# Expert phase: one SBUF buffer for the normed rows, a PSUM copy of them for the dot products, and a single output accumulator

A Trainium2 kernel in raw Bass, reviewed for correctness before it was run.

## The reference

~~~python
import functools
import jax, jax.numpy as jnp
from jax import lax
import numpy as np
D_MODEL = 1024
BATCH = 1
SEQ = 1024
DEPTH = 1
DEC_BATCH = 1
DEC_SEQ = 64
PAST_LEN = 512
CHUNK = 64
Q_BLOCK = 128
H_FOX = 8
HD_FOX = 64
D_FOX = H_FOX * HD_FOX
D_CONV = 512
CONV_WIDTH = 31
CONV_STATE = CONV_WIDTH - 1
H_MEM = 4
HD_MEM = 128
D_MEM = H_MEM * HD_MEM
N_MEM = 256
N_BRANCH = 3
PEER_HEADS = 8
PEER_NKEYS = 128
PEER_N = PEER_NKEYS * PEER_NKEYS
PEER_DK = 256
PEER_TOPK = 16
PEER_TOK_BLOCK = 128
EPS = 1e-6
OFF_Q = 0
OFF_K = OFF_Q + D_FOX
OFF_V = OFF_K + D_FOX
OFF_F = OFF_V + D_FOX
OFF_GLU = OFF_F + H_FOX
OFF_MQ = OFF_GLU + 2 * D_CONV
OFF_G = OFF_MQ + D_MEM
IN_COLS = OFF_G + N_BRANCH * D_MODEL
kernel_name = 'fox_conformer_memory_peer_stream_step'
def rmsnorm(x, w):
    xf = x.astype(jnp.float32)
    xf = xf * lax.rsqrt(jnp.mean(xf * xf, axis=-1, keepdims=True) + EPS)
    return (xf * w.astype(jnp.float32)).astype(x.dtype)
def layernorm(x, w, b):
    xf = x.astype(jnp.float32)
    mu = jnp.mean(xf, axis=-1, keepdims=True)
    xc = xf - mu
    var = jnp.mean(xc * xc, axis=-1, keepdims=True)
    out = xc * lax.rsqrt(var + EPS) * w.astype(jnp.float32) + b.astype(jnp.float32)
    return out.astype(x.dtype)
def project_in(x, norm_w, w_in, b_f):
    N, T = x.shape[:2]
    z = rmsnorm(x, norm_w) @ w_in
    q = z[..., OFF_Q:OFF_K].reshape(N, T, H_FOX, HD_FOX)
    k = z[..., OFF_K:OFF_V].reshape(N, T, H_FOX, HD_FOX)
    v = z[..., OFF_V:OFF_F].reshape(N, T, H_FOX, HD_FOX)
    logf = jax.nn.log_sigmoid((z[..., OFF_F:OFF_GLU] + b_f).astype(jnp.float32))
    glu = z[..., OFF_GLU:OFF_MQ]
    a = glu[..., :D_CONV] * jax.nn.sigmoid(glu[..., D_CONV:])
    mq = z[..., OFF_MQ:OFF_G].reshape(N, T, H_MEM, HD_MEM)
    gates = jax.nn.sigmoid(z[..., OFF_G:].reshape(N, T, N_BRANCH, D_MODEL))
    return q, k, v, logf, a, mq, gates
def fox_block(qb, k, v, q_term, k_term, q_pos, k_pos):
    s = jnp.einsum('nqhd,nkhd->nhqk', qb, k).astype(jnp.float32) * (HD_FOX ** -0.5)
    bias = jnp.swapaxes(q_term, 1, 2)[..., :, None] + jnp.swapaxes(k_term, 1, 2)[..., None, :]
    mask = k_pos[None, :] <= q_pos[:, None]
    s = jnp.where(mask, s + bias, -jnp.inf)
    p = jax.nn.softmax(s, axis=-1).astype(v.dtype)
    return jnp.einsum('nhqk,nkhd->nqhd', p, v)
def fox_prompt(q, k, v, logf):
    N, T = q.shape[:2]
    c = jnp.cumsum(logf, axis=1)
    nb = T // Q_BLOCK
    pos = jnp.arange(T)
    qb = jnp.swapaxes(q.reshape(N, nb, Q_BLOCK, H_FOX, HD_FOX), 0, 1)
    cb = jnp.swapaxes(c.reshape(N, nb, Q_BLOCK, H_FOX), 0, 1)
    pb = pos.reshape(nb, Q_BLOCK)
    out = lax.map(lambda blk: fox_block(blk[0], k, v, blk[1], -c, blk[2], pos), (qb, cb, pb))
    return jnp.swapaxes(out, 0, 1).reshape(N, T, H_FOX, HD_FOX)
def fox_sample(q, k, v, logf, ck, cv, clogf):
    P = ck.shape[1]
    S = q.shape[1]
    clogf = clogf.astype(jnp.float32)
    cnew = jnp.cumsum(logf, axis=1)
    suffix = lax.cumsum(clogf, axis=1, reverse=True) - clogf
    k_term = jnp.concatenate([suffix, -cnew], axis=1)
    keys = jnp.concatenate([ck.astype(k.dtype), k], axis=1)
    vals = jnp.concatenate([cv.astype(v.dtype), v], axis=1)
    return fox_block(q, keys, vals, cnew, k_term, P + jnp.arange(S), jnp.arange(P + S))
def conv_branch(a, hist, w_dw, b_dw, ln_w, ln_b, w_o):
    full = jnp.concatenate([hist.astype(a.dtype), a], axis=1)
    y = lax.conv_general_dilated(full, w_dw[:, None, :], window_strides=(1,), padding='VALID',
                                 dimension_numbers=('NWC', 'WIO', 'NWC'),
                                 feature_group_count=D_CONV) + b_dw
    y = jax.nn.silu(layernorm(y, ln_w, ln_b))
    return y @ w_o, full[:, -CONV_STATE:]
def mem_kv(mem, norm_w, w_kv, k_norm_w):
    N, M = mem.shape[:2]
    m = rmsnorm(mem, norm_w) @ w_kv
    mk = rmsnorm(m[..., :D_MEM].reshape(N, M, H_MEM, HD_MEM), k_norm_w)
    mv = m[..., D_MEM:].reshape(N, M, H_MEM, HD_MEM)
    return mk, mv
def mem_branch(mq, mk, mv, w_o):
    N, T = mq.shape[:2]
    s = jnp.einsum('nqhd,nkhd->nhqk', mq, mk.astype(mq.dtype)).astype(jnp.float32) * (HD_MEM ** -0.5)
    p = jax.nn.softmax(s, axis=-1).astype(mq.dtype)
    o = jnp.einsum('nhqk,nkhd->nqhd', p, mv.astype(mq.dtype))
    return o.reshape(N, T, D_MEM) @ w_o
def peer(h, w_q, keys1, keys2, u, v):
    N, T, D = h.shape
    n = N * T
    nb = -(-n // PEER_TOK_BLOCK)
    flat = jnp.pad(h.reshape(n, D), ((0, nb * PEER_TOK_BLOCK - n), (0, 0)))
    def block(xb):
        B = xb.shape[0]
        q = (xb @ w_q).reshape(B, PEER_HEADS, 2, PEER_DK // 2)
        s1 = jnp.einsum('bhd,hkd->bhk', q[:, :, 0], keys1).astype(jnp.float32)
        s2 = jnp.einsum('bhd,hkd->bhk', q[:, :, 1], keys2).astype(jnp.float32)
        v1, i1 = lax.top_k(s1, PEER_TOPK)
        v2, i2 = lax.top_k(s2, PEER_TOPK)
        cand = (v1[..., :, None] + v2[..., None, :]).reshape(B, PEER_HEADS, PEER_TOPK * PEER_TOPK)
        cidx = (i1[..., :, None] * PEER_NKEYS + i2[..., None, :]).reshape(B, PEER_HEADS, PEER_TOPK * PEER_TOPK)
        top, pos = lax.top_k(cand, PEER_TOPK)
        idx = jnp.take_along_axis(cidx, pos, axis=-1)
        g = jax.nn.softmax(top, axis=-1).astype(xb.dtype)
        ue = u[idx]
        ve = v[idx]
        act = jax.nn.gelu(jnp.einsum('bd,bhkd->bhk', xb, ue), approximate=False)
        return jnp.einsum('bhk,bhkd->bd', g * act, ve)
    out = lax.map(block, flat.reshape(nb, PEER_TOK_BLOCK, D))
    return out.reshape(nb * PEER_TOK_BLOCK, D)[:n].reshape(N, T, D)
def layer(x, conv_hist, mk, mv, fox_fn, w):
    N, T = x.shape[:2]
    q, k, v, logf, a, mq, gates = project_in(x, w['norm1'], w['w_in'], w['b_f'])
    q = rmsnorm(q, w['fox_qn'])
    k = rmsnorm(k, w['fox_kn'])
    o_fox = fox_fn(q, k, v, logf).reshape(N, T, D_FOX) @ w['w_fox_o']
    o_conv, conv_state = conv_branch(a, conv_hist, w['w_dw'], w['b_dw'], w['ln_w'], w['ln_b'], w['w_conv_o'])
    o_mem = mem_branch(rmsnorm(mq, w['mem_qn']), mk, mv, w['w_mem_o'])
    merged = gates[:, :, 0] * o_fox + gates[:, :, 1] * o_conv + gates[:, :, 2] * o_mem
    x = x + merged @ w['w_out']
    x = x + peer(rmsnorm(x, w['norm2']), w['pq'], w['pk1'], w['pk2'], w['pu'], w['pv'])
    return x, k, v, logf, conv_state
def setup_inputs(seed: int = 0) -> dict:
    key = jax.random.key(seed)
    ks = iter(jax.random.split(key, 40))
    def nrm(shape, scale):
        return jax.random.normal(next(ks), shape, jnp.float32) * scale
    def gain(shape):
        return 1.0 + nrm(shape, 0.05)
    L = DEPTH
    return {
        'x_prompt': nrm((BATCH, SEQ, D_MODEL), 1.0),
        'x_sample': nrm((DEC_BATCH, DEC_SEQ, D_MODEL), 1.0),
        'mem_prompt': nrm((BATCH, N_MEM, D_MODEL), 1.0),
        'cache_fox_k': nrm((L, DEC_BATCH, PAST_LEN, H_FOX, HD_FOX), 1.0),
        'cache_fox_v': nrm((L, DEC_BATCH, PAST_LEN, H_FOX, HD_FOX), 1.0),
        'cache_fox_logf': jax.nn.log_sigmoid(2.5 + nrm((L, DEC_BATCH, PAST_LEN, H_FOX), 0.5)),
        'cache_conv': nrm((L, DEC_BATCH, CONV_STATE, D_CONV), 0.5),
        'cache_mem_k': nrm((L, DEC_BATCH, N_MEM, H_MEM, HD_MEM), 1.0),
        'cache_mem_v': nrm((L, DEC_BATCH, N_MEM, H_MEM, HD_MEM), 1.0),
        'norm1_w': gain((L, D_MODEL)),
        'w_in': nrm((L, D_MODEL, IN_COLS), D_MODEL ** -0.5),
        'b_forget': 2.5 + nrm((L, H_FOX), 0.5),
        'fox_q_norm': gain((L, HD_FOX)),
        'fox_k_norm': gain((L, HD_FOX)),
        'w_fox_o': nrm((L, D_FOX, D_MODEL), D_FOX ** -0.5),
        'w_dw': nrm((L, CONV_WIDTH, D_CONV), CONV_WIDTH ** -0.5),
        'b_dw': nrm((L, D_CONV), 0.02),
        'conv_ln_w': gain((L, D_CONV)),
        'conv_ln_b': nrm((L, D_CONV), 0.02),
        'w_conv_o': nrm((L, D_CONV, D_MODEL), D_CONV ** -0.5),
        'mem_norm_w': gain((L, D_MODEL)),
        'w_mem_kv': nrm((L, D_MODEL, 2 * D_MEM), D_MODEL ** -0.5),
        'mem_q_norm': gain((L, HD_MEM)),
        'mem_k_norm': gain((L, HD_MEM)),
        'w_mem_o': nrm((L, D_MEM, D_MODEL), D_MEM ** -0.5),
        'w_out': nrm((L, D_MODEL, D_MODEL), D_MODEL ** -0.5),
        'norm2_w': gain((L, D_MODEL)),
        'peer_w_q': nrm((L, D_MODEL, PEER_HEADS * PEER_DK), D_MODEL ** -0.5),
        'peer_keys1': nrm((L, PEER_HEADS, PEER_NKEYS, PEER_DK // 2), (PEER_DK // 2) ** -0.5),
        'peer_keys2': nrm((L, PEER_HEADS, PEER_NKEYS, PEER_DK // 2), (PEER_DK // 2) ** -0.5),
        'peer_u': nrm((L, PEER_N, D_MODEL), D_MODEL ** -0.5),
        'peer_v': nrm((L, PEER_N, D_MODEL), 0.3),
    }
def reference(x_prompt, x_sample, mem_prompt, cache_fox_k, cache_fox_v, cache_fox_logf, cache_conv,
              cache_mem_k, cache_mem_v, norm1_w, w_in, b_forget, fox_q_norm, fox_k_norm, w_fox_o,
              w_dw, b_dw, conv_ln_w, conv_ln_b, w_conv_o, mem_norm_w, w_mem_kv, mem_q_norm, mem_k_norm,
              w_mem_o, w_out, norm2_w, peer_w_q, peer_keys1, peer_keys2, peer_u, peer_v):
    xp = x_prompt
    xs = x_sample
    pk, pv, pf, pc, pmk, pmv = [], [], [], [], [], []
    sk, sv, sf, sc = [], [], [], []
    for l in range(DEPTH):
        w = dict(norm1=norm1_w[l], w_in=w_in[l], b_f=b_forget[l], fox_qn=fox_q_norm[l], fox_kn=fox_k_norm[l],
                 w_fox_o=w_fox_o[l], w_dw=w_dw[l], b_dw=b_dw[l], ln_w=conv_ln_w[l], ln_b=conv_ln_b[l],
                 w_conv_o=w_conv_o[l], mem_qn=mem_q_norm[l], w_mem_o=w_mem_o[l], w_out=w_out[l],
                 norm2=norm2_w[l], pq=peer_w_q[l], pk1=peer_keys1[l], pk2=peer_keys2[l],
                 pu=peer_u[l], pv=peer_v[l])
        mk_p, mv_p = mem_kv(mem_prompt, mem_norm_w[l], w_mem_kv[l], mem_k_norm[l])
        hist0 = jnp.zeros((xp.shape[0], CONV_STATE, D_CONV), xp.dtype)
        xp, k_p, v_p, f_p, c_p = layer(xp, hist0, mk_p, mv_p, fox_prompt, w)
        pk.append(k_p); pv.append(v_p); pf.append(f_p); pc.append(c_p); pmk.append(mk_p); pmv.append(mv_p)
        fox_s = functools.partial(fox_sample, ck=cache_fox_k[l], cv=cache_fox_v[l], clogf=cache_fox_logf[l])
        xs, k_s, v_s, f_s, c_s = layer(xs, cache_conv[l], cache_mem_k[l], cache_mem_v[l], fox_s, w)
        sk.append(k_s); sv.append(v_s); sf.append(f_s); sc.append(c_s)
    return (xp, xs,
            jnp.stack(pk), jnp.stack(pv), jnp.stack(pf), jnp.stack(pc), jnp.stack(pmk), jnp.stack(pmv),
            jnp.stack(sk), jnp.stack(sv), jnp.stack(sf), jnp.stack(sc))
_drawn_inputs = setup_inputs
def setup_inputs(seed=0):
    import zlib
    import numpy as np
    out = dict(_drawn_inputs(seed))
    spreads = {}
    factors = {'cache_fox_logf': 21.532,
     'fox_q_norm': 4.113,
     'b_dw': 2.803,
     'conv_ln_b': 4.258,
     'mem_q_norm': 7.335}
    for name, (base, spread) in spreads.items():
        noise = np.random.default_rng([zlib.crc32(name.encode()), seed]).standard_normal(out[name].shape)
        drawn = base * np.exp(spread * noise) if base else spread * noise
        out[name] = __import__('jax').numpy.asarray(drawn.astype(out[name].dtype))
    for name, factor in factors.items():
        out[name] = (out[name] * factor).astype(out[name].dtype)
    return out
~~~

## The kernel before

This version passed the check below.

Parts that the change does not touch are left out, as marked.

~~~python
from contextlib import ExitStack
import concourse.bass as bass
from concourse import mybir
F32 = mybir.dt.float32
F32R = mybir.dt.float32r
U32 = mybir.dt.uint32
ALU = mybir.AluOpType
ACT = mybir.ActivationFunctionType
AX = mybir.AxisListType.X
P = 128
D = 1024
KC = D // P
SEQ = 1024
NT = SEQ // P
SAM = 64
SAMPLE = NT
PAST = 512
TOK = SEQ + P
HF, DF = 8, 64
HM, DM = 4, 128
NMEM = 256
DC = 512
CT = DC // P
CW = 31
HIST = CW - 1
NH, NK, TOPK = 8, 128, 16
EPS = 1e-6
MASKED = -1e30
LOWEST = -3.4e38
C_GLU = 3 * HF * DF + HF
C_MQ = C_GLU + 2 * DC
C_G = C_MQ + HM * DM
GATES = 3 * D
S0 = 1
BANK = 512
CONV_OUT = SEQ + HIST + SAM
# ... lines 37 to 73 left out
class Phase:
# ... lines 75 to 82 left out
    def sb(self, name, shape, dt=F32):
        return self.stack.enter_context(self.nc.sbuf_tensor(f"{self.tag}_{name}", shape, dt))
    def banks(self, name, n):
        return self.stack.enter_context(self.nc.psum_tensor(f"{self.tag}_{name}_ps", [P, n, BANK], F32))
    def sem(self, name, start=S0):
        sem = self.nc.alloc_semaphore(name=f"{self.tag}_{name}")
# ... lines 89 to 91 left out
    def start(self):
# ... lines 93 to 95 left out
        self.nc.all_engine_barrier()
    def sems(self, name, n, start=S0):
        return [self.sem(f"{name}{i}", start) for i in range(n)]
class Weights:
# ... lines 100 to 113 left out
def constants(nc, io, scr, c):
    with Phase(nc, "const") as p:
# ... lines 116 to 121 left out
        with nc.Block() as block:
            @block.sync
            def _(sp):
                for at, name, n in ((V_NORM1, "norm1_w", 8), (V_MEMNORM, "mem_norm_w", 8), (V_LNW, "conv_ln_w", 4),
                                    (V_LNB, "conv_ln_b", 4), (V_BDW, "b_dw", 4)):
                    sp.dma_start(rows[at:at + n, :], io[name][0].rearrange("(n p) -> n p", p=P)).then_inc(loaded, 16)
                sp.dma_start(dw[:], io["w_dw"][0]).then_inc(loaded, 16)
                sp.dma_start(hist[:], io["cache_conv"][0, 0]).then_inc(loaded, 16)
                sp.wait_ge(loaded, S0 + 7 * 16)
            @block.gpsimd
            def _(pool):
                pool.memset(c.ident[:], 0.0).then_inc(zeroed, 1)
                pool.memset(c.causal[:], 0.0).then_inc(zeroed, 1)
                pool.wait_ge(zeroed, S0 + 2)
# ... lines 136 to 140 left out
            def _(pe):
                pe.wait_ge(loaded, S0 + 7 * 16)
                pe.wait_ge(made, S0 + 1)
                pe.transpose(ps[:, 0, 0:V_ROWS], rows[:], c.ident[0:V_ROWS, 0:V_ROWS]).then_inc(turned, 1)
                for j in range(CT):
                    pe.transpose(ps[:, 1, j * CW:(j + 1) * CW], dw[:, j * P:(j + 1) * P], c.ident[0:CW, 0:CW]).then_inc(turned, 1)
                    pe.transpose(ps[:, 2, j * HIST:(j + 1) * HIST], hist[:, j * P:(j + 1) * P],
                                 c.ident[0:HIST, 0:HIST]).then_inc(turned, 1)
            @block.vector
            def _(dve):
# ... lines 151 to 158 left out
class Chunk:
    def __init__(self, name, kind, bank, src, width, head=0, gain=None, rows_out=None, turn=None, turned_out=None):
        self.name, self.kind, self.bank, self.src, self.width = name, kind, bank, src, width
        self.head, self.gain, self.rows_out, self.turn, self.turned_out = head, gain, rows_out, turn, turned_out
def project(nc, c, tag, x_tile, vec0, w, chunks, tiles, xT_out=None, forget=None, a_cols=None, ahead=None):
    with Phase(nc, tag) as p:
# ... lines 165 to 203 left out
        with nc.Block() as block:
            @block.sync
            def _(sp):
                sp.dma_start(x[0][:], x_tile(Tile(0, 0))).then_inc(s_x[0], 16)
                for ch in norms:
                    sp.dma_start(gains[ch.name][:], ch.gain.partition_broadcast(P)).then_inc(s_gain, 16)
                w.load(sp)
                if ahead is not None:
                    ahead.load(sp, 3)
                def load(T):
                    n = SAM if T.sample else P
                    sp.wait_ge(s_xturn[T.b], S0 + T.u)
                    sp.dma_start(x[T.b][0:n, :], x_tile(T)).then_inc(s_x[T.b], 16)
                def emit(T):
                    n = SAM if T.sample else P
# ... lines 219 to 238 left out
            def _(act):
                def square(T):
                    act.wait_ge(s_x[T.b], S0 + 16 * (T.u + 1))
                    if T.sample:
                        act.wait_ge(s_zero, S0 + 1)
                    act.wait_ge(s_rx, S0 + T.n)
                    act.wait_ge(s_ssx, S0 + T.n)
                    act.activation(junk[:], x[T.b][:], ACT.Square, accum_out=ssx[:]).then_inc(s_ssx, 1)
                    act.wait_ge(s_ssx, S0 + T.n + 1)
                    act.wait_ge(s_xn, S0 + T.n)
# ... lines 249 to 258 left out
                def emit(T):
                    if not T.last:
                        square(T.next())
                    for k, ch in enumerate(chunks):
                        if ch.kind == "norm":
                            act.wait_ge(s_chunk[T.b], S0 + n_chunks * T.u + k + 1)
                            act.wait_ge(s_ss, S0 + n_norms * T.n + norms.index(ch))
                            act.activation(squares[ch.name][:], pC[:, ch.bank, :], ACT.Square).then_inc(s_sq, 1)
                            act.wait_ge(s_ss, S0 + n_norms * T.n + norms.index(ch) + 1)
                            act.wait_ge(s_z1, S0 + n_norms * T.n + norms.index(ch))
# ... lines 269 to 319 left out
            def _(dve):
                def norm_x(T):
                    dve.wait_ge(s_rx, S0 + T.n + 1)
                    dve.wait_ge(s_x[T.b], S0 + 16 * (T.u + 1))
                    dve.reciprocal(rx[:], rx[:]).then_inc(s_rxi, 1)
                    dve.wait_ge(s_rxi, S0 + T.n + 1)
                    dve.tensor_scalar(x[T.b][:], x[T.b][:], rx[:, 0:1], None, ALU.mult).then_inc(s_xn, 1)
                def emit(T):
                    n = T.n
                    if not T.last:
                        N = T.next()
# ... lines 331 to 335 left out
                    for k, ch in enumerate(chunks):
                        if ch.kind == "norm":
                            m = norms.index(ch)
                            H = BANK // ch.head
                            heads = lambda ap: ap.rearrange("p (h d) -> p h d", d=ch.head)
                            dve.wait_ge(s_sq, S0 + n_norms * n + m + 1)
                            dve.wait_ge(s_rs, S0 + n_norms * n + m)
                            dve.tensor_reduce(sums[ch.name][:], heads(squares[ch.name][:]), AX, ALU.add).then_inc(s_ss, 1)
                            dve.wait_ge(s_rs, S0 + n_norms * n + m + 1)
                            dve.reciprocal(scales[ch.name][:], scales[ch.name][:]).then_inc(s_rsi, 1)
# ... lines 346 to 355 left out
                            dve.tensor_tensor(heads(rows[ch.name][:]), heads(rows[ch.name][:]),
                                              gains[ch.name][:].unsqueeze(1).broadcast_to([P, H, ch.head]),
                                              ALU.mult).then_inc(s_rows[ch.name], 1)
                        elif ch.kind == "copy":
                            dve.wait_ge(s_chunk[T.b], S0 + n_chunks * T.u + k + 1)
# ... lines 361 to 364 left out
                        elif ch.kind == "glu_gate":
# ... lines 366 to 368 left out
                            dve.wait_ge(s_turn["ga"], S0 + n)
                            dve.tensor_tensor(rows["ga"][:], pC[:, a.bank, :], rows[ch.name][:], ALU.mult).then_inc(s_rows["ga"], 1)
                            dve.wait_ge(s_rows["ga"], S0 + n + 1)
                            dve.sem_inc(s_free[a.bank], 1)
                            dve.sem_inc(s_free[ch.bank], 1)
                        elif ch.kind == "forget":
# ... lines 375 to 377 left out
                            dve.sem_inc(s_free[ch.bank], 1)
                dve.wait_ge(s_gain, S0 + 16 * n_norms)
                norm_x(Tile(0, 0))
                tiles(dve, emit)
def decay(nc, io, scr, c, ahead):
    NC = PAST // P
    with Phase(nc, "decay") as p:
# ... lines 385 to 407 left out
        with nc.Block() as block:
# ... lines 409 to 476 left out
            def _(dve):
# ... lines 478 to 497 left out
                s.link(dve.tensor_scalar(key_row[:, 0:SEQ], cum[:, 0:SEQ], -float(DF) ** 0.5, None, ALU.mult))
                dve.tensor_scalar(key_row[:, SEQ + PAST:], cum[:, SEQ:TOK], -float(DF) ** 0.5, None, ALU.mult).then_inc(rows_ready, 1)
def gates_and_conv(nc, io, scr, c, w):
    NG, TILES = GATES // BANK, NT + 1
    X_RING = 3
    raw, ready = w.buf["gates"], w.ready["gates"]
    with Phase(nc, "gates") as p:
# ... lines 505 to 527 left out
        with nc.Block() as block:
            @block.sync
            def _(sp):
                for t in range(TILES):
                    if t >= X_RING:
                        sp.wait_ge(s_xl, S0 + t - X_RING + 1)
                    sp.dma_start(x[t % X_RING][:].rearrange("p k n -> p (k n)"), scr["xT"][t]).then_inc(s_x[t % X_RING], 16)
                def chunk(n, b, i, last=False):
                    if not last:
# ... lines 537 to 539 left out
                    def store(t, bank, u):
                        sp.wait_ge(s_sig, S0 + TILES * n + t + 3)
                        sp.dma_start(scr["gates"][t, :, bass.ds(n * BANK, BANK)], g[:, bank, :]).then_inc(s_out[bank], 16)
                    over_tiles(sp, store)
                with sp.Fori(0, NG // 2 - 1) as i:
# ... lines 545 to 581 left out
            def _(act):
# ... lines 583 to 586 left out
                for t in range(TILES):
                    act.wait_ge(s_x[t % X_RING], S0 + 16 * (t // X_RING + 1))
                    copy(xh[:, t], x[t % X_RING][:]).then_inc(s_xh, 1)
                with act.Fori(0, NG // 2) as i:
# ... lines 591 to 620 left out
SLOTS = 3
def attention(nc, c, tag, heads, K, dh, q_cols, k_cols, v_tiles, units, loads, out, ahead=None):
    scale = float(dh) ** -0.5
    U = len(units)
    n_groups = sum(len(u.groups) for u in units)
    assert 2 * U % SLOTS == 0 and max(len(u.groups) for u in units) <= 2
    with Phase(nc, tag) as p:
# ... lines 628 to 634 left out
        S = [p.banks(f"scores{b}", 2) for b in range(SLOTS)]
        T = p.banks("turned", 1)
        O = p.banks("out", 1)
# ... lines 638 to 661 left out
        with nc.Block() as block:
            @block.tensor
            def _(pe):
                def score_bank(i, a, k):
# ... lines 666 to 679 left out
                    if last:
                        ins.then_inc(s_scores[a.slot], 1)
                def scores(i, a):
                    for k in range(2):
                        score_bank(i, a, k * BANK)
# ... lines 685 to 733 left out
            def _(act):
                def exps(i, a):
# ... lines 736 to 739 left out
                    act.activation(probs[s][0:u.rows, 0:u.keys],
                                   S[s][0:u.rows, :, :].rearrange("p a n -> p (a n)")[:, 0:u.keys], ACT.Exp,
                                   bias=bias[0:u.rows, s:s + 1], scale=scale, accum_out=total[0:u.rows, s:s + 1]).then_inc(s_exp[s], 1)
                def rest(i, a, ahead):
                    keep(act, lambda dst, src: act.activation(dst, src, ACT.Copy), a, 0)
# ... lines 745 to 748 left out
            def _(dve):
                def maxes(i, a):
# ... lines 751 to 755 left out
                    dve.wait_ge(s_exp[s], S0 + a.before)
                    dve.tensor_scalar(bias[0:u.rows, s:s + 1], top[0:u.rows, s:s + 1], -scale, None, ALU.mult).then_inc(s_bias[s], 1)
                def rest(i, a, ahead):
                    u, s = a.unit, a.slot
# ... lines 760 to 763 left out
                    dve.wait_ge(s_o[s], S0 + a.before)
                    dve.reciprocal(inv[0:u.rows, s:s + 1], total[0:u.rows, s:s + 1]).then_inc(s_inv[s], 1)
                    dve.wait_ge(s_inv[s], S0 + a.before + 1)
                    dve.wait_ge(s_pv[s], S0 + a.before + 1)
# ... lines 768 to 808 left out
def memory_attention(nc, io, scr, c, ahead):
    M = NMEM // P
# ... lines 811 to 819 left out
def merge(nc, io, scr, c, w, ahead):
    BK = DC // P
    with Phase(nc, "merge") as p:
# ... lines 823 to 836 left out
        PRODS = 6
        p.start()
        with nc.Block() as block:
# ... lines 840 to 868 left out
            def _(pe):
                def turn_branches(T):
# ... lines 871 to 878 left out
                    for j in range(CT):
                        ins = pe.transpose(pY[0:n, 0, j * P:(j + 1) * P], y[T.b][:, j, 0:n], c.ident[:])
                    ins.then_inc(s_y, 1)
                def emit(T):
                    n, N = (SAM if T.sample else P), T.n
# ... lines 884 to 931 left out
            def _(dve):
                def norm_y(T):
                    n, N = (SAM if T.sample else P), T.n
                    dve.wait_ge(s_y, S0 + N + 1)
                    dve.wait_ge(s_std, S0 + N)
                    dve.bn_stats(stats[0:n, :], pY[0:n, 0, :]).then_inc(s_ln, 1)
# ... lines 938 to 946 left out
                def emit(T):
# ... lines 948 to 951 left out
                    for br, (g_at, use) in enumerate(((0, 0), (2, 1), (1, 2))):
                        for h in range(2):
# ... lines 954 to 962 left out
                            if br:
                                dve.tensor_tensor(m[b][0:n, cols], m[b][0:n, cols], part[0:n, cols], ALU.add).then_inc(s_gate, 1)
                                step = step + 1
                                dve.wait_ge(s_gate, S0 + step)
# ... lines 967 to 971 left out
U_RING, V_RING = 8, 8
GROUP = 4
COLS = 32
DIAGS = 6
HEADS_AHEAD = 4
V_LAG = 6
STEPS = NH * TOPK * NT + NH * TOPK // 2
HEADS = NH * (NT + 1)
ROUTE, SCORES_READ = 23, 6
def tile_of(n):
    return min(n // (NH * TOPK), SAMPLE)
def head_of(n):
# ... lines 984 to 987 left out
def head_end(H):
    return TOPK * (H + 1) if H < NH * NT else NH * TOPK * NT + TOPK // 2 * (H - NH * NT + 1)
def tile_end(t):
    return head_end(NH * (t + 1) - 1)
def experts(nc, io, scr, c, w):
    with Phase(nc, "peer") as p:
        wq, w_out = w.buf["w_q"], w.buf["w_out"]
        keysT = p.sb("keys_T", [P, 2 * NH, NK])
        u = [p.sb(f"u_rows{k}", [P, D]) for k in range(U_RING)]
        v = [p.sb(f"v_rows{k}", [P, D]) for k in range(V_RING)]
        h2 = [p.sb(f"h2_{b}", [P, D]) for b in range(2)]
        x2 = [p.sb(f"x2_{b}", [P, D]) for b in range(2)]
        mT, gain, h2T = p.sb("merged_T", [P, KC, P]), p.sb("norm2_gain", [P, D]), p.sb("h2_T", [P, KC, P])
        ss, root, inv = p.sb("x2_sum", [P, 1]), p.sb("x2_root", [P, 1]), p.sb("x2_scale", [P, 1])
        idx = p.sb("expert_idx", [P, HEADS_AHEAD, TOPK], U32)
        g = p.sb("expert_gate", [P, HEADS_AHEAD, TOPK])
        twins = p.sb("twin_identity", [P, SAM])
        twin_idx = p.sb("twin_idx", [P, HEADS_AHEAD, TOPK // 2], U32)
        twin_g = p.sb("twin_gate", [P, HEADS_AHEAD, TOPK // 2])
        dots, gl, wt = (p.sb(n, [P, COLS]) for n in ("dots", "gelu", "weights"))
        diag = [p.sb(f"diag{k}", [P, P]) for k in range(DIAGS)]
        qs, qT = p.sb("q", [P, 2 * NK]), p.sb("q_T", [P, 2, P])
        top, topi, topf = p.sb("side_top", [P, 2, TOPK]), p.sb("side_idx", [P, 2, TOPK], U32), p.sb("side_idx_f", [P, 2, TOPK])
        hot = p.sb("one_hot", [P, 2 * TOPK * TOPK])
        cand, crest = hot[:, 0:TOPK * TOPK], hot[:, TOPK * TOPK:]
        rep = cand.rearrange("p (s k) -> p s k", s=2)
        best, pos = p.sb("best", [P, TOPK]), p.sb("best_pos", [P, TOPK], U32)
        split, splitf = p.sb("pos_split", [P, 2, TOPK], U32), p.sb("pos_split_f", [P, 2, TOPK])
        pick = p.sb("picked", [P, 2 * TOPK])
        iota = p.sb("iota", [P, TOPK])
        ebias, ex, esum, einv = p.sb("exp_bias", [P, 1]), p.sb("exps", [P, TOPK]), p.sb("exp_sum", [P, 1]), p.sb("exp_scale", [P, 1])
        acc, pQ, pS, pH = p.banks("acc", 4), p.banks("q", 1), p.banks("scores", 1), p.banks("h2_T", 2)
        s_keys, s_kturn, s_kkeep, s_iota = (p.sem(n) for n in ("keys_in_sbuf", "keys_turned", "keysT_kept", "iota"))
        s_u, s_v = p.sems("u_gathered", U_RING, start=0), p.sems("v_gathered", V_RING, start=0)
        s_dot, s_sum, s_diag = p.sem("dots"), p.sem("sums"), p.sem("diagonals")
        s_gelu, s_wt = p.sem("gelu"), p.sem("weights")
        s_h2, s_hturn, s_hT = (p.sem(n) for n in ("h2_normed", "h2_turned", "h2T_kept"))
        s_m, s_x, s_gain = p.sems("merged_in_sbuf", 2), p.sems("x_in_sbuf", 2), p.sem("gain_in_sbuf")
        s_mturn, s_mT, s_outp = p.sem("merged_turned"), p.sem("mergedT_kept"), p.sem("out_projected")
        s_sq, s_root, s_inv = p.sem("x2_squares"), p.sem("x2_root"), p.sem("x2_scale")
        s_x2, s_y, s_yout = (p.sem(n) for n in ("x2_summed", "y_rows", "y_stored"))
        s_q, s_qk, s_qt, s_qtk, s_sc = (p.sem(n) for n in ("q", "q_kept", "q_turned", "qT_kept", "side_scores"))
        s_route, s_eb, s_ex, s_done, s_inve, s_gate = (p.sem(n) for n in ("route_step", "exp_bias", "exps", "routed", "exp_scale", "gates"))
        s_twins, s_tidx, s_tg = p.sem("twins"), p.sem("twin_idx"), p.sem("twin_gates")
        x_p = io["x_prompt"][0].rearrange("(t p) d -> t p d", p=P)
        y_p = io["y_prompt"][0].rearrange("(t p) d -> t p d", p=P)
        p.start()
        with nc.Block() as block:
            @block.sync
            def _(sp):
                for s, name in enumerate(("peer_keys1", "peer_keys2")):
                    sp.dma_start(u[s][:].rearrange("p (h d) -> p h d", h=NH), io[name][0].rearrange("h k d -> k h d")).then_inc(s_keys, 16)
                sp.dma_start(h2[0][:], scr["m"][0]).then_inc(s_m[0], 16)
                w.load(sp)
                sp.dma_start(gain[:], io["norm2_w"][0].partition_broadcast(P)).then_inc(s_gain, 16)
                def load_x(t):
                    halves = [io["x_sample"][0]] * 2 if t == SAMPLE else [x_p[t, 0:SAM, :], x_p[t, SAM:P, :]]
                    for k, half in enumerate(halves):
                        sp.dma_start(x2[t % 2][k * SAM:(k + 1) * SAM, :], half).then_inc(s_x[t % 2], 16)
                load_x(0)
                sp.dma_start(h2[1][:], scr["m"][1]).then_inc(s_m[1], 16)
                load_x(1)
                for t in range(1, NT):
                    sp.wait_ge(s_dot, S0 + tile_end(t - 1))
                    sp.dma_start(h2[(t + 1) % 2][:], scr["m"][t + 1]).then_inc(s_m[(t + 1) % 2], 16)
                    sp.wait_ge(s_y, S0 + t)
                    sp.dma_start(y_p[t - 1], x2[(t - 1) % 2][:]).then_inc(s_yout, 16)
                    sp.wait_ge(s_yout, S0 + 16 * t)
                    load_x(t + 1)
                sp.wait_ge(s_y, S0 + NT)
                sp.dma_start(y_p[NT - 1], x2[(NT - 1) % 2][:]).then_inc(s_yout, 16)
                sp.wait_ge(s_y, S0 + NT + 1)
                sp.dma_start(io["y_sample"][0], x2[SAMPLE % 2][0:SAM, :]).then_inc(s_yout, 16)
                sp.wait_ge(s_yout, S0 + 16 * (NT + 1))
            @block.gpsimd
            def _(pool):
# ... lines 1064 to 1069 left out
                for n in range(STEPS + V_LAG):
                    if n < STEPS:
# ... lines 1072 to 1077 left out
                        if n >= U_RING:
                            pool.wait_ge(s_dot, S0 + n - U_RING + 1)
                        pool.indirect_dma_start(u[n % U_RING][:], None, io["peer_u"][0],
                                                bass.IndirectOffsetOnAxis(ap=rows_of(n), axis=0)).then_inc(s_u[n % U_RING], 16)
                    m = n - V_LAG
                    if m >= 0:
                        if m >= V_RING:
                            pool.wait_ge(s_sum, S0 + m - V_RING + 1)
                        pool.indirect_dma_start(v[m % V_RING][:], None, io["peer_v"][0],
                                                bass.IndirectOffsetOnAxis(ap=rows_of(m), axis=0)).then_inc(s_v[m % V_RING], 16)
            @block.tensor
            def _(pe):
# ... lines 1090 to 1092 left out
                    if h >= 2:
                        pe.wait_ge(s_kkeep, S0 + h - 1)
                    for s in range(2):
                        ins = pe.transpose(pH[:, h % 2, s * P:(s + 1) * P], u[s][:, h * P:(h + 1) * P], c.ident[:])
                    ins.then_inc(s_kturn, 1)
                pe.wait_ge(s_kkeep, S0 + NH)
                for n in w.parts:
                    pe.wait_ge(w.ready[n], S0 + 16 * w.pieces)
                def turn_merged(t):
                    pe.wait_ge(s_m[t % 2], S0 + 16 * (t // 2 + 1))
                    pe.wait_ge(s_hT, S0 + t)
                    for k in range(KC):
                        ins = pe.transpose(pH[:, k // 4, (k % 4) * P:(k % 4 + 1) * P], h2[t % 2][:, k * P:(k + 1) * P], c.ident[:])
                    ins.then_inc(s_mturn, 1)
                def project_out(t, i):
                    if i == 0:
                        pe.wait_ge(s_mT, S0 + t + 1)
                    h, k = i // KC, i % KC
                    ins = pe.matmul(pH[:, h, :], mT[:, k, :], w_out[:, k, h * BANK:(h + 1) * BANK], start=(k == 0), stop=(k == KC - 1))
                    if i == 2 * KC - 1:
                        ins.then_inc(s_outp, 1)
                def turn_h2(t):
                    pe.wait_ge(s_h2, S0 + t + 1)
                    for k in range(KC):
                        ins = pe.transpose(pH[:, k // 4, (k % 4) * P:(k % 4 + 1) * P], h2[t % 2][:, k * P:(k + 1) * P], c.ident[:])
                    ins.then_inc(s_hturn, 1)
                def query(R):
                    pe.wait_ge(s_hT, S0 + R // NH + 1)
                    pe.wait_ge(s_qk, S0 + R)
                    for k in range(KC):
                        ins = pe.matmul(pQ[:, 0, 0:2 * NK], h2T[:, k, :], wq[:, k, R % NH * 2 * NK:(R % NH + 1) * 2 * NK],
                                        start=(k == 0), stop=(k == KC - 1))
                    ins.then_inc(s_q, 1)
                def turn_query(R):
# ... lines 1127 to 1146 left out
                for n in range(STEPS):
# ... lines 1148 to 1155 left out
                        elif step == (11 if t < SAMPLE else 8):
                            score(H + 3)
                    if t < SAMPLE:
                        if at == 2:
                            turn_merged(t + 1)
                        elif 8 <= at < 8 + 4 * KC and at % 2 == 0:
                            project_out(t + 1, (at - 8) // 2)
                        elif at == 3 * TOPK + 14:
                            turn_h2(t + 1)
                    if n == (tile_end(t - 1) if t else 0) and t >= 2:
                        pe.wait_ge(s_y, S0 + t - 1)
                    rows = SAM if t == SAMPLE else P
                    pe.wait_ge(s_diag, S0 + n + 1)
                    pe.wait_ge(s_v[n % V_RING], 16 * (n // V_RING + 1))
                    for h in range(2):
                        ins = pe.matmul(acc[0:rows, 2 * (t % 2) + h, :], diag[n % DIAGS][:, 0:rows], v[n % V_RING][:, h * BANK:(h + 1) * BANK],
                                        start=(at == 0), stop=(n == tile_end(t) - 1), skip_group_check=True)
                    ins.then_inc(s_sum, 1)
            @block.scalar
            def _(act):
                for h in range(NH):
                    act.wait_ge(s_kturn, S0 + h + 1)
                    act.activation(keysT[:, 2 * h:2 * h + 2, :], pH[:, h % 2, 0:2 * P].rearrange("p (s k) -> p s k", s=2), ACT.Copy)\
                       .then_inc(s_kkeep, 1)
                act.wait_ge(s_twins, S0 + 1)
                def keep_merged(t):
                    act.wait_ge(s_mturn, S0 + t + 1)
                    act.activation(mT[:], pH[:].rearrange("p a (k t) -> p (a k) t", t=P), ACT.Copy).then_inc(s_mT, 1)
                def square(t):
                    act.wait_ge(s_x2, S0 + t + 1)
                    act.wait_ge(s_inv, S0 + t)
                    act.activation(h2[t % 2][:], x2[t % 2][:], ACT.Square, accum_out=ss[:]).then_inc(s_sq, 1)
                    act.wait_ge(s_sq, S0 + t + 1)
                    act.activation(root[:], ss[:], ACT.Sqrt, scale=1.0 / D, bias=c.eps[:, 0:1]).then_inc(s_root, 1)
                def keep_h2(t):
                    act.wait_ge(s_hturn, S0 + t + 1)
                    act.wait_ge(s_q, S0 + NH * t)
                    act.activation(h2T[:], pH[:].rearrange("p a (k t) -> p (a k) t", t=P), ACT.Copy).then_inc(s_hT, 1)
                def keep_query(R):
                    act.wait_ge(s_q, S0 + R + 1)
                    act.wait_ge(s_qt, S0 + R)
                    act.activation(qs[:], pQ[:, 0, 0:2 * NK], ACT.Copy).then_inc(s_qk, 1)
                def keep_turned(R):
                    act.wait_ge(s_qt, S0 + R + 1)
                    act.wait_ge(s_sc, S0 + R)
                    act.activation(qT[:], pQ[:, 0, 2 * P:4 * P].rearrange("p (s t) -> p s t", s=2), ACT.Copy).then_inc(s_qtk, 1)
                def exps(R):
                    act.wait_ge(s_eb, S0 + R + 1)
                    act.wait_ge(s_gate, S0 + R)
                    act.activation(ex[:], best[:], ACT.Exp, bias=ebias[:, 0:1], accum_out=esum[:]).then_inc(s_ex, 1)
                def diagonals(G):
                    act.wait_ge(s_wt, S0 + G + 1)
                    for n in range(GROUP * G, GROUP * (G + 1)):
                        if n >= DIAGS:
                            act.wait_ge(s_sum, S0 + n - DIAGS + 1)
                        rows = SAM if tile_of(n) == SAMPLE else P
                        act.activation(diag[n % DIAGS][:, 0:rows], twins[:] if rows == SAM else c.ident[:], ACT.Copy,
                                       scale=wt[:, n % COLS:n % COLS + 1]).then_inc(s_diag, 1)
                def gelu(G):
                    cols = slice(GROUP * G % COLS, GROUP * G % COLS + GROUP)
                    act.wait_ge(s_dot, S0 + GROUP * (G + 1))
                    act.activation(gl[:, cols], dots[:, cols], ACT.Gelu).then_inc(s_gelu, 1)
                keep_merged(0)
# ... lines 1219 to 1258 left out
            def _(dve):
                dve.wait_ge(s_iota, S0 + 1)
                dve.tensor_tensor(twins[:], c.ident[:, 0:SAM], c.ident[:, SAM:P], ALU.add).then_inc(s_twins, 1)
                s = Chain(dve, s_route)
                sides = [pS[:, 0, i * NK:(i + 1) * NK] for i in range(2)]
                pairs = lambda ap: ap.rearrange("p (m a) -> p m a", a=TOPK)
                def route(R, piece):
# ... lines 1266 to 1296 left out
                    elif piece == 8:
                        s.wait()
                        s.step(dve.max(best[:, 8:16], crest))
                        s.wait()
                        dve.tensor_scalar(ebias[:], best[:, 0:1], -1.0, None, ALU.mult).then_inc(s_eb, 1)
                    elif piece == 9:
                        s.wait()
# ... lines 1304 to 1322 left out
                    elif piece == 15:
                        s.wait()
                        if R >= HEADS_AHEAD:
                            dve.wait_ge(s_sum, S0 + head_end(R - HEADS_AHEAD))
                        dve.scalar_tensor_tensor(idx[:, a, :], pick[:, 0:TOPK], float(NK), pick[:, TOPK:], ALU.mult, ALU.add).then_inc(s_done, 1)
                        assert s.taken == ROUTE * (R + 1), s.taken
                        if R >= NH * NT:
# ... lines 1330 to 1335 left out
                def gate(R):
# ... lines 1337 to 1339 left out
                    dve.wait_ge(s_inve, S0 + R + 1)
                    dve.tensor_scalar(g[:, a, :], ex[:], einv[:, 0:1], None, ALU.mult).then_inc(s_gate, 1)
                    if R >= NH * NT:
                        dve.wait_ge(s_gate, S0 + R + 1)
                        halves(twin_g[:, a, :], g[:, a, :], s_tg)
                def residual(t):
                    dve.wait_ge(s_x[t % 2], S0 + 32 * (t // 2 + 1))
                    dve.wait_ge(s_outp, S0 + t + 1)
                    dve.tensor_tensor(x2[t % 2][:], pH[:].rearrange("p a n -> p (a n)"), x2[t % 2][:], ALU.add).then_inc(s_x2, 1)
                def normed(t):
                    dve.wait_ge(s_root, S0 + t + 1)
                    dve.reciprocal(inv[:], root[:]).then_inc(s_inv, 1)
                    dve.wait_ge(s_inv, S0 + t + 1)
                    dve.scalar_tensor_tensor(h2[t % 2][:], x2[t % 2][:], inv[:, 0:1], gain[:], ALU.mult, ALU.mult).then_inc(s_h2, 1)
                def total(t):
                    rows = SAM if t == SAMPLE else P
                    dve.wait_ge(s_sum, S0 + tile_end(t))
                    dve.tensor_tensor(x2[t % 2][0:rows, :], acc[0:rows, 2 * (t % 2):2 * (t % 2) + 2, :].rearrange("p a n -> p (a n)"),
                                      x2[t % 2][0:rows, :], ALU.add).then_inc(s_y, 1)
                def dot(n):
                    dve.wait_ge(s_u[n % U_RING], 16 * (n // U_RING + 1))
                    dve.tensor_tensor_reduce(u[n % U_RING][:], u[n % U_RING][:], h2[tile_of(n) % 2][:], 1.0, 0.0, ALU.mult, ALU.add,
                                             dots[:, n % COLS:n % COLS + 1]).then_inc(s_dot, 1)
                def weights(G):
                    H, j = head_of(GROUP * G)
                    cols = slice(GROUP * G % COLS, GROUP * G % COLS + GROUP)
                    if j == 0:
                        if H >= NH * NT:
                            dve.wait_ge(s_tg, S0 + 2 * (H - NH * NT + 1))
                        else:
                            dve.wait_ge(s_gate, S0 + H + 1)
                    gates = (twin_g if H >= NH * NT else g)[:, H % HEADS_AHEAD, j:j + GROUP]
                    dve.wait_ge(s_gelu, S0 + G + 1)
                    dve.tensor_tensor(wt[:, cols], gl[:, cols], gates, ALU.mult).then_inc(s_wt, 1)
                dve.wait_ge(s_gain, S0 + 16)
                residual(0)
                normed(0)
                for R in range(2):
                    for piece in range(16):
                        route(R, piece)
                gate(0)
                for n in range(STEPS):
                    t, (H, j) = tile_of(n), head_of(n)
                    h = H - NH * t
                    dot(n)
                    if n % GROUP == 1 and n > GROUP:
                        weights(n // GROUP - 1)
                    if t < SAMPLE:
                        route(H + 2, j)
                        if j == 8:
                            gate(H + 1)
                        if (h, j) == (2, 14):
                            residual(t + 1)
                        elif (h, j) == (3, 6):
                            normed(t + 1)
                    else:
                        if H + 2 < HEADS:
                            route(H + 2, 2 * j)
                            route(H + 2, 2 * j + 1)
                        if j == 4 and H + 1 < HEADS:
                            gate(H + 1)
                    if t and n == tile_end(t - 1) + 12:
                        total(t - 1)
                weights(STEPS // GROUP - 1)
                total(SAMPLE)
OUTS = (("y_prompt", (1, SEQ, D)), ("y_sample", (1, SAM, D)),
        ("fox_k_prompt", (1, 1, SEQ, HF, DF)), ("fox_v_prompt", (1, 1, SEQ, HF, DF)), ("fox_logf_prompt", (1, 1, SEQ, HF)),
        ("conv_prompt", (1, 1, HIST, DC)),
        ("mem_k_prompt", (1, 1, NMEM, HM, DM)), ("mem_v_prompt", (1, 1, NMEM, HM, DM)),
        ("fox_k_sample", (1, 1, SAM, HF, DF)), ("fox_v_sample", (1, 1, SAM, HF, DF)), ("fox_logf_sample", (1, 1, SAM, HF)),
        ("conv_sample", (1, 1, HIST, DC)))
class Constants:
    pass
def build(nc, io, phases=99):
    scr = {name: nc.dram_tensor(f"scr_{name}", shape, F32).ap() for name, shape in (
# ... lines 1415 to 1418 left out
    with ExitStack() as stack:
        c = Constants()
        c.ident = stack.enter_context(nc.sbuf_tensor("identity", [P, P], F32))
        c.vec = stack.enter_context(nc.sbuf_tensor("feature_vectors", [P, V_ROWS], F32))
        c.causal = stack.enter_context(nc.sbuf_tensor("causal_mask", [P, P], F32))
        c.eps = stack.enter_context(nc.sbuf_tensor("eps", [P, 1], F32))
# ... lines 1425 to 1436 left out
def front(nc, io, scr, c, phases):
    with ExitStack() as stack:
        c.aT = stack.enter_context(nc.sbuf_tensor("conv_input_T", [P, CT, 2 * HIST + SEQ + SAM], F32))
        c.dw = stack.enter_context(nc.sbuf_tensor("conv_taps", [P, CT, CW], F32))
        c.forget = stack.enter_context(nc.sbuf_tensor("forget_logits", [P, NT + 1, HF], F32))
# ... lines 1442 to 1450 left out
        F = HF * DF
# ... lines 1452 to 1483 left out
INS = ("x_prompt", "x_sample", "mem_prompt", "cache_fox_k", "cache_fox_v", "cache_fox_logf", "cache_conv",
# ... lines 1485 to 1487 left out
def kernel(**inputs):
# ... lines 1489 to 1494 left out
    for name in INS:
        a = _np.ascontiguousarray(inputs[name])
        arrays[f"in_{name}"] = a
        io[name] = nc.dram_tensor(f"in_{name}", a.shape, _mybir.dt.from_np(a.dtype), kind="ExternalInput").ap()
    for name, shape in OUTS:
        io[name] = nc.dram_tensor(f"out_{name}", shape, F32, kind="ExternalOutput").ap()
# ... lines 1501 to 1504 left out
~~~

## The change

The change halves the SBUF that the expert phase spends on merged and normed rows by keeping one `h2` buffer instead of two. At the start of each token tile, VectorE copies the normed rows into two PSUM banks, `pN`. All dot products of that tile read the copy, so `h2` is free early for the next merged tile. The two banks come from shrinking the accumulator from four banks to two, so TensorE now waits for the previous tile's `total` before it starts a new one. `total` moves from step 12 to step 7 of the next tile to keep that wait short.

~~~diff
--- before.py
+++ after.py
@@ -994,9 +994,9 @@
         wq, w_out = w.buf["w_q"], w.buf["w_out"]
         keysT = p.sb("keys_T", [P, 2 * NH, NK])
         u = [p.sb(f"u_rows{k}", [P, D]) for k in range(U_RING)]
         v = [p.sb(f"v_rows{k}", [P, D]) for k in range(V_RING)]
-        h2 = [p.sb(f"h2_{b}", [P, D]) for b in range(2)]
+        h2 = p.sb("h2", [P, D])
         x2 = [p.sb(f"x2_{b}", [P, D]) for b in range(2)]
         mT, gain, h2T = p.sb("merged_T", [P, KC, P]), p.sb("norm2_gain", [P, D]), p.sb("h2_T", [P, KC, P])
         ss, root, inv = p.sb("x2_sum", [P, 1]), p.sb("x2_root", [P, 1]), p.sb("x2_scale", [P, 1])
         idx = p.sb("expert_idx", [P, HEADS_AHEAD, TOPK], U32)
@@ -1015,15 +1015,15 @@
         split, splitf = p.sb("pos_split", [P, 2, TOPK], U32), p.sb("pos_split_f", [P, 2, TOPK])
         pick = p.sb("picked", [P, 2 * TOPK])
         iota = p.sb("iota", [P, TOPK])
         ebias, ex, esum, einv = p.sb("exp_bias", [P, 1]), p.sb("exps", [P, TOPK]), p.sb("exp_sum", [P, 1]), p.sb("exp_scale", [P, 1])
-        acc, pQ, pS, pH = p.banks("acc", 4), p.banks("q", 1), p.banks("scores", 1), p.banks("h2_T", 2)
+        acc, pQ, pS, pH, pN = p.banks("acc", 2), p.banks("q", 1), p.banks("scores", 1), p.banks("h2_T", 2), p.banks("h2", 2)
         s_keys, s_kturn, s_kkeep, s_iota = (p.sem(n) for n in ("keys_in_sbuf", "keys_turned", "keysT_kept", "iota"))
         s_u, s_v = p.sems("u_gathered", U_RING, start=0), p.sems("v_gathered", V_RING, start=0)
         s_dot, s_sum, s_diag = p.sem("dots"), p.sem("sums"), p.sem("diagonals")
         s_gelu, s_wt = p.sem("gelu"), p.sem("weights")
-        s_h2, s_hturn, s_hT = (p.sem(n) for n in ("h2_normed", "h2_turned", "h2T_kept"))
-        s_m, s_x, s_gain = p.sems("merged_in_sbuf", 2), p.sems("x_in_sbuf", 2), p.sem("gain_in_sbuf")
+        s_h2, s_hturn, s_hT, s_place = (p.sem(n) for n in ("h2_normed", "h2_turned", "h2T_kept", "h2_in_psum"))
+        s_m, s_x, s_gain = p.sem("merged_in_sbuf"), p.sems("x_in_sbuf", 2), p.sem("gain_in_sbuf")
         s_mturn, s_mT, s_outp = p.sem("merged_turned"), p.sem("mergedT_kept"), p.sem("out_projected")
         s_sq, s_root, s_inv = p.sem("x2_squares"), p.sem("x2_root"), p.sem("x2_scale")
         s_x2, s_y, s_yout = (p.sem(n) for n in ("x2_summed", "y_rows", "y_stored"))
         s_q, s_qk, s_qt, s_qtk, s_sc = (p.sem(n) for n in ("q", "q_kept", "q_turned", "qT_kept", "side_scores"))
@@ -1036,21 +1036,24 @@
             @block.sync
             def _(sp):
                 for s, name in enumerate(("peer_keys1", "peer_keys2")):
                     sp.dma_start(u[s][:].rearrange("p (h d) -> p h d", h=NH), io[name][0].rearrange("h k d -> k h d")).then_inc(s_keys, 16)
-                sp.dma_start(h2[0][:], scr["m"][0]).then_inc(s_m[0], 16)
+                sp.dma_start(h2[:], scr["m"][0]).then_inc(s_m, 16)
                 w.load(sp)
                 sp.dma_start(gain[:], io["norm2_w"][0].partition_broadcast(P)).then_inc(s_gain, 16)
                 def load_x(t):
                     halves = [io["x_sample"][0]] * 2 if t == SAMPLE else [x_p[t, 0:SAM, :], x_p[t, SAM:P, :]]
                     for k, half in enumerate(halves):
                         sp.dma_start(x2[t % 2][k * SAM:(k + 1) * SAM, :], half).then_inc(s_x[t % 2], 16)
                 load_x(0)
-                sp.dma_start(h2[1][:], scr["m"][1]).then_inc(s_m[1], 16)
+                def load_merged(t):
+                    sp.wait_ge(s_hturn, S0 + t)
+                    sp.wait_ge(s_place, S0 + t)
+                    sp.dma_start(h2[:], scr["m"][t]).then_inc(s_m, 16)
                 load_x(1)
+                load_merged(1)
                 for t in range(1, NT):
-                    sp.wait_ge(s_dot, S0 + tile_end(t - 1))
-                    sp.dma_start(h2[(t + 1) % 2][:], scr["m"][t + 1]).then_inc(s_m[(t + 1) % 2], 16)
+                    load_merged(t + 1)
                     sp.wait_ge(s_y, S0 + t)
                     sp.dma_start(y_p[t - 1], x2[(t - 1) % 2][:]).then_inc(s_yout, 16)
                     sp.wait_ge(s_yout, S0 + 16 * t)
                     load_x(t + 1)
@@ -1098,12 +1101,12 @@
                 pe.wait_ge(s_kkeep, S0 + NH)
                 for n in w.parts:
                     pe.wait_ge(w.ready[n], S0 + 16 * w.pieces)
                 def turn_merged(t):
-                    pe.wait_ge(s_m[t % 2], S0 + 16 * (t // 2 + 1))
+                    pe.wait_ge(s_m, S0 + 16 * (t + 1))
                     pe.wait_ge(s_hT, S0 + t)
                     for k in range(KC):
-                        ins = pe.transpose(pH[:, k // 4, (k % 4) * P:(k % 4 + 1) * P], h2[t % 2][:, k * P:(k + 1) * P], c.ident[:])
+                        ins = pe.transpose(pH[:, k // 4, (k % 4) * P:(k % 4 + 1) * P], h2[:, k * P:(k + 1) * P], c.ident[:])
                     ins.then_inc(s_mturn, 1)
                 def project_out(t, i):
                     if i == 0:
                         pe.wait_ge(s_mT, S0 + t + 1)
@@ -1113,9 +1116,9 @@
                         ins.then_inc(s_outp, 1)
                 def turn_h2(t):
                     pe.wait_ge(s_h2, S0 + t + 1)
                     for k in range(KC):
-                        ins = pe.transpose(pH[:, k // 4, (k % 4) * P:(k % 4 + 1) * P], h2[t % 2][:, k * P:(k + 1) * P], c.ident[:])
+                        ins = pe.transpose(pH[:, k // 4, (k % 4) * P:(k % 4 + 1) * P], h2[:, k * P:(k + 1) * P], c.ident[:])
                     ins.then_inc(s_hturn, 1)
                 def query(R):
                     pe.wait_ge(s_hT, S0 + R // NH + 1)
                     pe.wait_ge(s_qk, S0 + R)
@@ -1161,15 +1164,15 @@
                         elif 8 <= at < 8 + 4 * KC and at % 2 == 0:
                             project_out(t + 1, (at - 8) // 2)
                         elif at == 3 * TOPK + 14:
                             turn_h2(t + 1)
-                    if n == (tile_end(t - 1) if t else 0) and t >= 2:
-                        pe.wait_ge(s_y, S0 + t - 1)
+                    if t and at == 0:
+                        pe.wait_ge(s_y, S0 + t)
                     rows = SAM if t == SAMPLE else P
                     pe.wait_ge(s_diag, S0 + n + 1)
                     pe.wait_ge(s_v[n % V_RING], 16 * (n // V_RING + 1))
                     for h in range(2):
-                        ins = pe.matmul(acc[0:rows, 2 * (t % 2) + h, :], diag[n % DIAGS][:, 0:rows], v[n % V_RING][:, h * BANK:(h + 1) * BANK],
+                        ins = pe.matmul(acc[0:rows, h, :], diag[n % DIAGS][:, 0:rows], v[n % V_RING][:, h * BANK:(h + 1) * BANK],
                                         start=(at == 0), stop=(n == tile_end(t) - 1), skip_group_check=True)
                     ins.then_inc(s_sum, 1)
             @block.scalar
             def _(act):
@@ -1183,9 +1186,9 @@
                     act.activation(mT[:], pH[:].rearrange("p a (k t) -> p (a k) t", t=P), ACT.Copy).then_inc(s_mT, 1)
                 def square(t):
                     act.wait_ge(s_x2, S0 + t + 1)
                     act.wait_ge(s_inv, S0 + t)
-                    act.activation(h2[t % 2][:], x2[t % 2][:], ACT.Square, accum_out=ss[:]).then_inc(s_sq, 1)
+                    act.activation(h2[:], x2[t % 2][:], ACT.Square, accum_out=ss[:]).then_inc(s_sq, 1)
                     act.wait_ge(s_sq, S0 + t + 1)
                     act.activation(root[:], ss[:], ACT.Sqrt, scale=1.0 / D, bias=c.eps[:, 0:1]).then_inc(s_root, 1)
                 def keep_h2(t):
                     act.wait_ge(s_hturn, S0 + t + 1)
@@ -1349,17 +1352,22 @@
                 def normed(t):
                     dve.wait_ge(s_root, S0 + t + 1)
                     dve.reciprocal(inv[:], root[:]).then_inc(s_inv, 1)
                     dve.wait_ge(s_inv, S0 + t + 1)
-                    dve.scalar_tensor_tensor(h2[t % 2][:], x2[t % 2][:], inv[:, 0:1], gain[:], ALU.mult, ALU.mult).then_inc(s_h2, 1)
+                    dve.scalar_tensor_tensor(h2[:], x2[t % 2][:], inv[:, 0:1], gain[:], ALU.mult, ALU.mult).then_inc(s_h2, 1)
+                h2_rows = pN[:].rearrange("p a n -> p (a n)")
+                def place(t):
+                    dve.wait_ge(s_h2, S0 + t + 1)
+                    dve.tensor_copy(h2_rows, h2[:]).then_inc(s_place, 1)
+                    dve.wait_ge(s_place, S0 + t + 1)
                 def total(t):
                     rows = SAM if t == SAMPLE else P
                     dve.wait_ge(s_sum, S0 + tile_end(t))
-                    dve.tensor_tensor(x2[t % 2][0:rows, :], acc[0:rows, 2 * (t % 2):2 * (t % 2) + 2, :].rearrange("p a n -> p (a n)"),
+                    dve.tensor_tensor(x2[t % 2][0:rows, :], acc[0:rows, :, :].rearrange("p a n -> p (a n)"),
                                       x2[t % 2][0:rows, :], ALU.add).then_inc(s_y, 1)
                 def dot(n):
                     dve.wait_ge(s_u[n % U_RING], 16 * (n // U_RING + 1))
-                    dve.tensor_tensor_reduce(u[n % U_RING][:], u[n % U_RING][:], h2[tile_of(n) % 2][:], 1.0, 0.0, ALU.mult, ALU.add,
+                    dve.tensor_tensor_reduce(u[n % U_RING][:], u[n % U_RING][:], h2_rows, 1.0, 0.0, ALU.mult, ALU.add,
                                              dots[:, n % COLS:n % COLS + 1]).then_inc(s_dot, 1)
                 def weights(G):
                     H, j = head_of(GROUP * G)
                     cols = slice(GROUP * G % COLS, GROUP * G % COLS + GROUP)
@@ -1380,8 +1388,10 @@
                 gate(0)
                 for n in range(STEPS):
                     t, (H, j) = tile_of(n), head_of(n)
                     h = H - NH * t
+                    if n == (tile_end(t - 1) if t else 0):
+                        place(t)
                     dot(n)
                     if n % GROUP == 1 and n > GROUP:
                         weights(n // GROUP - 1)
                     if t < SAMPLE:
@@ -1397,9 +1407,9 @@
                             route(H + 2, 2 * j)
                             route(H + 2, 2 * j + 1)
                         if j == 4 and H + 1 < HEADS:
                             gate(H + 1)
-                    if t and n == tile_end(t - 1) + 12:
+                    if t and n == tile_end(t - 1) + 7:
                         total(t - 1)
                 weights(STEPS // GROUP - 1)
                 total(SAMPLE)
 OUTS = (("y_prompt", (1, SEQ, D)), ("y_sample", (1, SAM, D)),
~~~

## The check

The check is the build for the chip, then a run in the instruction-level simulator with its race detector on. The run must end, and the outputs must be finite and agree with the reference within bounds. The ways it can end:

A. it passes
B. a data race: two accesses to the same memory (SBUF, PSUM or DRAM) that nothing orders, a PSUM bank conflict among them
C. a semaphore race: a wait that different increments can meet, or an increment or clear that is not ordered with a wait and can change what the wait sees
D. deadlock or hang: instructions wait on each other for ever, whether the build finds the cycle, the simulator stops, or the run times out
E. NaN or inf turns up in an output or on the way
F. wrong values: finite, but they differ from the reference by more than the check allows
G. a read of memory that was never written or still holds another tile's data, or an access out of bounds
H. the build refuses the kernel: no space, an operand or instruction that the hardware rules do not allow, or a check of the builder such as low-precision accumulation
I. the chip stops the program with an error

## The review, before the run

**PSUM space.** acc 2 + q 1 + scores 1 + h2_T 2 + h2 2 = 8 banks, the same total as before. `pN` is fp32, and each dot has one SBUF and one PSUM input, which the Trainium skill's PSUM page allows. Safe.

**`h2`, now single.** The cycle for tile t has six links:
- The DMA writes `h2`, and `turn_merged` reads it after `s_m >= S0 + 16*(t+1)`.
- `square` overwrites it after `s_x2`, which follows `s_outp`, `s_mT` and `s_mturn`.
- `normed` writes it after `s_root`.
- `turn_h2` reads it after `s_h2`.
- `place` reads it after `s_h2`.
- - The next load waits on both `s_hturn` and `s_place` at `S0 + t + 1`.

Every link is a semaphore. Safe.

**`s_m`, now single.** Load t+1 is issued only after `turn_h2(t)`, which lies behind the wait on load t. Two loads are never in flight together. Loads 0, 1 and 2..8 make nine, matching nine waits.

**`acc`, now single.** `total(t-1)` waits for `s_sum` at `tile_end(t-1)`. TensorE waits for `s_y >= S0 + t` at `at == 0`, before the `start` matmul. There is no bank conflict, and the 64-row sample tile is also covered.

**Deadlock around the new `s_y` wait.** Let n0 = 128t. TensorE stops at n0 until VectorE finishes step n0+7.
- `dot(n0+7)` needs gather n0+7. Pool must first issue v gather n0, which needs only `s_sum >= S0 + n0 - 7`.
- `weights(n0/4)` at n0+5 needs `gelu(n0/4)`, which needs dots through n0+3.
- Diagonal n0+5 needs `s_sum >= S0 + n0`, which is reachable. Diagonal n0+6 needs matmul n0, but its weights come only at n0+9, after `total`.
- Routing head 8t+2 uses scores issued at step 11 of head 8t-1, at n0-5.
- In the sample tile, `route(66, 15)` needs `s_sum` at `head_end(62)` = 1008, below 1024.

No cycle appears. ScalarE's main loop is not shown, so the position of `exps` there stays a small risk.

**Load queue.** `load_merged(1)` waits for `place(0)`, and everything needed to reach `place(0)` is already queued before it. Safe.

**`pN`, the least trusted place.** Its writer is `dve.tensor_copy(h2_rows, h2[:]).then_inc(s_place, 1)`. Its readers are the 128 dots of a prompt tile.

Read after write is covered by `dve.wait_ge(s_place, S0 + t + 1)`. The opposite direction is not. `place(t)` overwrites `pN` after `dot(n0-1)` of the previous tile has read it, and its only wait is `s_h2 >= S0 + t + 1`. That was met in the previous tile, around step (3, 6).

Between the two, VectorE runs only `route(8t+1, 15)`. Its `s.wait()` covers chain steps issued before that dot. Its `s_sum` wait is for `head_end(8t-3)`, also old. Its last instruction increments `s_done`, which VectorE does not wait on for prompt heads. So no wait depends on `dot(n0-1)` having completed; one on `s_dot >= S0 + n` would.

First occurrence: t = 1, n = 128, against `dot(127)`. At t = 8 the twin-index code may close it, and at t = 0 there is no earlier reader.

In-order streaming probably makes this harmless in values. However, the kernel elsewhere guards same-engine reuse: `act.wait_ge(s_rx, S0 + T.n)` appears to hold ScalarE's rewrite of `ssx` until its own square root has read it. Whether the detector demands such a wait is the open question. The old code had no such pair here, because the next writer of `h2` was a DMA gated by `s_dot`.

**Numerics and shapes.** fp32 throughout, row extents unchanged, and no element is read before it is written.

A 0.38, B 0.46, C 0.01, D 0.09, E 0.01, F 0.02, G 0.01, H 0.02, I 0.00

Forecast: B.

## The result

The version failed with a data race.

~~~text
RaceCondition: Single-core race (core 0)
WRITE(peer_h2_ps) without proper synchronization with prior op READ(peer_h2_ps) which is DVE instruction #1517, but this WRITE is only synchronized with DVE instructions through #1516.
Prior Instruction I-26063 : DVE TENSOR_TENSOR_REDUCE wait:S[peer_u_gathered7]>=256 out=[dt.float32@peer_u_rows7_set:[[1024, 128], [1, 1024]], dt.float32@peer_dots_set+31:[[32, 128], [1, 1]]] in=[dt.float32@peer_u_rows7_set:[[1024, 128], [1, 1024]], dt.float32@peer_h2_ps_set:[[1024, 128], [1, 1024]], 0, 1] isa_opcode=174 verify=True op_name=TENSOR_TENSOR_REDUCE rd1_en=True subdim=0 shape=CustomDveShape.TTSS imm2=0.0 row=1 perf_max=0 stateful=False 
Current Instruction I-26068 : DVE TensorCopy wait:S[peer_h2_normed]>=3 out=[dt.float32@peer_h2_ps_set:[[1024, 128], [1, 1024]]] in=[dt.float32@peer_h2_set:[[1024, 128], [1, 1024]]]  update:S[peer_h2_in_psum]++1
~~~

## The repair

A later version passed the same check. Against the failing version:

~~~diff
--- before.py
+++ after.py
@@ -1351,18 +1351,20 @@
                     dve.tensor_tensor(x2[t % 2][:], pH[:].rearrange("p a n -> p (a n)"), x2[t % 2][:], ALU.add).then_inc(s_x2, 1)
                 def normed(t):
                     dve.wait_ge(s_root, S0 + t + 1)
                     dve.reciprocal(inv[:], root[:]).then_inc(s_inv, 1)
                     dve.wait_ge(s_inv, S0 + t + 1)
                     dve.scalar_tensor_tensor(h2[:], x2[t % 2][:], inv[:, 0:1], gain[:], ALU.mult, ALU.mult).then_inc(s_h2, 1)
                 h2_rows = pN[:].rearrange("p a n -> p (a n)")
                 def place(t):
                     dve.wait_ge(s_h2, S0 + t + 1)
+                    if t:
+                        dve.wait_ge(s_dot, S0 + tile_end(t - 1))
                     dve.tensor_copy(h2_rows, h2[:]).then_inc(s_place, 1)
                     dve.wait_ge(s_place, S0 + t + 1)
                 def total(t):
                     rows = SAM if t == SAMPLE else P
                     dve.wait_ge(s_sum, S0 + tile_end(t))
                     dve.tensor_tensor(x2[t % 2][0:rows, :], acc[0:rows, :, :].rearrange("p a n -> p (a n)"),
                                       x2[t % 2][0:rows, :], ALU.add).then_inc(s_y, 1)
                 def dot(n):
                     dve.wait_ge(s_u[n % U_RING], 16 * (n // U_RING + 1))
~~~

## Why

The change moved the operand of every dot product from `h2` in SBUF to `pN` in PSUM. VectorE is the only writer and the only reader of `pN`. `place(t)` overwrites `pN` with `dve.tensor_copy(h2_rows, h2[:]).then_inc(s_place, 1)`. The dots of tile t-1 read the same banks through `h2_rows`. The only wait before the copy is `dve.wait_ge(s_h2, S0 + t + 1)`, which says that the new rows exist. Nothing says that the old rows have been read.

**The tool's two instructions can be counted out.**
- The copy waits for `peer_h2_normed` at 3. With `S0 = 1`, `S0 + t + 1 = 3` gives t = 1, so it is `place(1)`, emitted at n = 128.
- The reader waits for `peer_u_gathered7` at 256. In `16 * (n // U_RING + 1)`, with `U_RING` = 8, that gives `n // 8 = 15`. Ring slot 7 then gives n = 127.
- The output column `peer_dots_set+31` agrees, because 127 % 32 = 31. The reader is `dot(127)`, the last dot of tile 0.

**No wait in between covers that dot.**
- The `s_h2` wait of `place(1)` is met by `normed(1)`, emitted at head 3, j = 6, which is n = 54.
- At n = 127 the group test `n % GROUP == 1` fails, so no `weights` runs. Only `route(9, 15)` stands between the dot and the copy.
- Its `s.wait()` covers chain steps issued before the dot. That fits the report's "synchronized with DVE instructions through #1516" against a read at #1517, although the body of `Chain` is not printed.
- Its `s_sum` wait is for `head_end(5)` = 96, far below 128.
- Its printed increment on `s_done` is not waited on by VectorE in prompt heads.

Program order on one engine did not count as order for the detector.

The version before had no such pair. The next writer of an `h2` buffer from outside VectorE was a DMA behind `sp.wait_ge(s_dot, S0 + tile_end(t - 1))`. The change removed that wait with the double buffer. `load_merged` waits on `s_hturn` and `s_place`, which protect `h2` but not `pN`.

**The repair** adds `if t:` and `dve.wait_ge(s_dot, S0 + tile_end(t - 1))` before the copy. `s_dot` starts at `S0` and rises by one per completed dot, so `S0 + tile_end(0)` = 129 is reached only when all 128 dots of tile 0, `dot(127)` included, are done. This orders the read before the write, so it cures the race as the checker defines it. The guard `if t:` leaves out t = 0, which has no earlier reader. The wait cannot deadlock on its own queue, because those dots stand earlier in it. These two lines are the whole repair.

The report stops at the first conflict. That tiles 2 to 7 would be reported too follows from the same code but was not run; at tile 8 the twin-index code, which is not printed, may order the pair. The passing run also bears out the single `h2`, the single `s_m`, the two-bank `acc` and the earlier `total`.

## On a chip

Probably only the checker objects: VectorE runs its queue in order, and at least one instruction of `route(9, 15)` stands between the dot's read and the copy's write. The Trainium skill's VectorE page measures data hazards between two VectorE instructions without a semaphore only for a read after a write, and says one intervening VectorE instruction removes them; it does not measure a write after a read. No chip run is shown, so this remains an inference from that page and the code.

## The review in hindsight

The review was right, down to the pair: it named "t = 1, n = 128, against `dot(127)`" and the wait that the repair adds, `s_dot`.

The deciding step was to ask two questions of the new buffer instead of one. After finding that `s_place` covers read after write, it wrote "The opposite direction is not". It then listed the printed waits between the last reader and the next writer: `s_h2`, the chain's `s.wait()`, and `s_sum` at `head_end(8t-3)`. It showed that each was met by events older than the dot.

It left open whether the detector demands a wait between two instructions of one engine, and kept 0.38 on a pass for that reason. The `ssx` example it cited is a write after a read on one engine, as here. More evidence, on VectorE itself, lay in the changed code: `place` and `normed` both wait on semaphores that VectorE itself increments. Those are read-after-write cases, so they would have raised the odds without proving the point. No real flaw.

## What to carry to other kernels

When a buffer moves so that its writer and readers sit on the same engine, check both directions: that the readers wait for the write, and that the next write waits for the last reader to complete. The race detector here did not accept program order on VectorE for a write after a read. When a change deletes a wait along with an old buffer, ask which reuse it protected and whether the replacement buffer needs the same count; here the count removed from the DMA queue is the one the repair placed before the copy.
